# A change to a kernel

A Trainium2 kernel in raw Bass. Each change is traced through the code before it is run; then its result is given, and at the end why.

## The inputs

From the reference program:

~~~python
D_MODEL = 1024
BATCH = 1
SEQ = 512
DEPTH = 2
CHUNK = 64
Q_BLOCK = 128
HEAD_DIM = 64
N_HEADS_TOTAL = D_MODEL // HEAD_DIM
N_HEADS_B = N_HEADS_TOTAL // 4
N_HEADS_A = (N_HEADS_TOTAL - N_HEADS_B) // 2
N_HEADS_C = N_HEADS_TOTAL - N_HEADS_A - N_HEADS_B
DIFF_QK_DIM = HEAD_DIM // 2
DIFF_V_DIM = HEAD_DIM
WIDTH_A = N_HEADS_A * HEAD_DIM
WIDTH_B = N_HEADS_B * DIFF_V_DIM
WIDTH_C = N_HEADS_C * HEAD_DIM
B_QK_WIDTH = N_HEADS_B * 2 * DIFF_QK_DIM
D_MIX = WIDTH_A + WIDTH_B + WIDTH_C
IN_COLS = 3 * WIDTH_A + 2 * B_QK_WIDTH + WIDTH_B + 3 * WIDTH_C
LEFT_CHUNKS = 8
BAND = (LEFT_CHUNKS + 1) * CHUNK
REL_CLIP = 128
D_FF = 2816
NORM_EPS = 1e-6
NEG_INF = -1e30
FFN_RESIDUAL_WEIGHT = 0.5
N_META = 16
GROUP_HEAD_DIM = 64
D_MIX_2 = D_MODEL
ATTN_HEADS = 8
ATTN_HEAD_DIM = 64
D_ATTN = ATTN_HEADS * ATTN_HEAD_DIM
D_CONV = D_MIX_2 // 4
D_SC = D_MIX_2 - D_ATTN - D_CONV
CONV_KERNEL = 31
SC_KERNEL = 3
FFN_KERNEL = 3
RMS_EPS = 1e-6
LN_EPS = 1e-5
D_IN = sum(IN_SPLITS)
def setup_inputs(seed=0):
    out = dict(first_inputs(seed))
    for name, value in second_inputs(seed + 1).items():
        if name != "x":
            out[name + "_2"] = value
    return out
def setup_inputs(seed=0):
    import zlib
    import numpy as np
    out = dict(_drawn_inputs(seed))
    spreads = {}
    factors = {'diff_lambda_q1': 2.984,
     'diff_lambda_k1': 7.104,
     'a_dw_b_2': 4.28,
     'a_ln_g_2': 2.871,
     'a_ln_b_2': 8.0}
    for name, (base, spread) in spreads.items():
        noise = np.random.default_rng([zlib.crc32(name.encode()), seed]).standard_normal(out[name].shape)
        drawn = base * np.exp(spread * noise) if base else spread * noise
        out[name] = __import__('jax').numpy.asarray(drawn.astype(out[name].dtype))
    for name, factor in factors.items():
        out[name] = (out[name] * factor).astype(out[name].dtype)
    return out
~~~

## The kernel

This version passes the check below. Parts that the changes do not touch are left out, as marked.

~~~python
import math
from contextlib import ExitStack
import concourse.bass as bass
from concourse import mybir
F32 = mybir.dt.float32
F32R = mybir.dt.float32r
ALU = mybir.AluOpType
ACT = mybir.ActivationFunctionType
AX = mybir.AxisListType
P = 128
D = 1024
KD = D // P
FF = 2816
KF = FF // P
SEQ = 512
META = 16
LEAD = 4
LAYERS = 2
PAIR = 2 * P
QTM = (SEQ + META) // 2
UP_ITERS = FF // PAIR
UP_GRAN = 4 * UP_ITERS
# ... lines 23 to 59 left out
TAPS = 31
# ... lines 61 to 66 left out
PAR_DWB, PAR_LNG, PAR_LNB, PAR_SUBLN, PAR_SCW = 176, 180, 184, 188, 190
# ... lines 68 to 78 left out
class Stack:
    def __init__(self, n, s, T, off, nh, TW, NT, GL, evf_layer, conv):
        self.n, self.s = n, s
        self.T, self.off = T, off
        self.nh, self.w = nh, T // nh
        self.TW, self.NT = TW, NT
        self.GL = GL
        self.evf_layer = evf_layer
        self.conv = conv
class Ffn:
    def __init__(self, gb, gb2, ev, hb, gate, up, upoff, down):
        self.gb, self.gb2, self.ev, self.hb = gb, gb2, ev, hb
        self.gate, self.up, self.upoff, self.down = gate, up, upoff, down
LAG1 = 2
# ... lines 93 to 98 stand in the diff
    steps = [Step() for s in range(n + LAG1 + 1)]
    for s, st in enumerate(steps):
        st.pv = []
        if s < n:
            st.sc = s
            if s % 4 == 1:
                st.vt = s // 4
        if LAG1 <= s < n + LAG1:
# ... lines 107 to 152 left out
def schedule2():
# ... lines 154 to 169 left out
    last = [("h", PW2 + 1, hf, t) for hf in range(2) for t in range(8)]
# ... lines 171 to 191 left out
KIND = ["F1", "M1", "F1"] * LAYERS + ["M2", "F2"] * LAYERS
LAYER = [g // 3 for g in range(3 * LAYERS)] + [g // 2 for g in range(2 * LAYERS)]
NSTAGES = len(KIND)
LATE = [[2, 3] if k[0] == "M" else [3] for k in KIND]
OFF = [META if k[1] == "1" else 0 for k in KIND[:-1]] + [META - LEAD]
# ... lines 197 to 213 left out
class Chain:
    def __init__(self, eng, sem):
        self.eng, self.sem = eng, sem
# ... lines 217 to 221 left out
    def wait(self):
        self.eng.wait_ge(self.sem, self.base + self.n)
def program(nc, I, out):
    with ExitStack() as ctx:
        def sb(name, shape, dt=F32):
            return ctx.enter_context(nc.sbuf_tensor(name, shape, dt))
        def sem(name):
# ... lines 229 to 238 stand in the diff
        r = sb("r", [P, TM])
        par = sb("par", [P, PAR_COLS])
        ident = sb("ident", [P, P])
        ones = sb("ones", [P, SEQ])
        eps = sb("eps", [P, 1])
        distr = sb("distr", [P, SEQ], F32R)
        strict = sb("strict", [P, P])
        later = sb("later", [P, P])
        bd = sb("bd", [P, P])
        negc = sb("negc", [P, P])
        negr, identr = sb("negr", [P, P], F32R), sb("identr", [P, P], F32R)
# ... lines 250 to 256 left out
        ps = ctx.enter_context(nc.psum_tensor("ps", [P, 8, 512], F32))
# ... lines 258 to 262 left out
        area = ExitStack()
        xout = area.enter_context(nc.sbuf_tensor("xout", [P, 4, D], F32))
        area.close()
        area = ExitStack()
        hhi = area.enter_context(nc.sbuf_tensor("hhi", [P, KF, TM], F32R))
        hlo = area.enter_context(nc.sbuf_tensor("hlo", [P, KF, TM], F32R))
        area.close()
        area = ExitStack()
        def ab(name, shape, dt=F32):
            return area.enter_context(nc.sbuf_tensor(name, shape, dt))
# ... lines 273 to 291 left out
        area = ExitStack()
        skip = ab("m2_skip0", [P, 2 * TM])
        apad = ab("m2_apad", [P, 2, TAPS - 1 + TM])
        aconv = ab("m2_aconv", [P, 2, TM])
        skip = ab("m2_skip1", [P, 9 * TM - 2 * (TAPS - 1 + TM) - 2 * TM])
        scx, scc = ab("m2_scx", [P, 2 + TM]), ab("m2_scc", [P, TM])
        area.close()
        area = ExitStack()
# ... lines 300 to 311 left out
        m2.pt16 = [ab(f"m2_pt16{i}", [2 * META, P]) for i in range(2)]
        m2.ahi = ab("m2_ahi", [P, 2, TM], F32R)
        m2.alo = ab("m2_alo", [P, 2, TM], F32R)
        m2.lsq = ab("m2_lsq", [P, 2, TM])
        m2.lrs = ab("m2_lrs", [P, TM])
        m2.u, m2.e = m2.wf[2][0:8, 0:TM], m2.wf[2][0:8, TM:2 * TM]
        m2.lf, m2.nf = m2.wf[1][0:8, 0:TM], m2.wf[1][0:8, TM:2 * TM]
        m2.nfx = ab("m2_nfx", [P, TM], F32R)
        m2.nmax = [ab(f"m2_nmax{i}", [P, 2]) for i in range(3)]
        m2.sums = [ab(f"m2_sums{i}", [P, 2]) for i in range(3)]
# ... lines 322 to 327 stand in the diff
        area = ExitStack()
        skip = ab("m2_skip", [P, 2 * KD * TM])
        late2 = ab("m2_late", [P, 8, 1024], F32R)
        area.close()
        area = ExitStack()
        skip = ab("first_skip", [P, 2 * 18 * TM])
        raw2 = ab("raw2", [P, 1024])
        prow = [ab(f"prow{i}", [P, P]) for i in range(6)]
        metain = ab("metain", [META, D])
# ... lines 337 to 344 left out
        def semaphores(b):
            s = Record()
            s.weights_landed = [sem(f"{b}_weights_landed{i}") for i in range(2)]
            s.weights_hi = sem(f"{b}_weights_hi")
            s.weights_split = sem(f"{b}_weights_split")
            s.granules_done = sem(f"{b}_granules_done")
            s.hidden_free = sem(f"{b}_hidden_free")
            s.gate_in = sem(f"{b}_gate_in")
            s.silu_done = sem(f"{b}_silu_done")
            s.hidden_done = sem(f"{b}_hidden_done")
            s.hidden_hi = sem(f"{b}_hidden_hi")
            s.hidden_lo = sem(f"{b}_hidden_lo")
# ... lines 357 to 380 left out
            s.y_summed = sem("y_summed")
            s.y_added = sem("y_added")
            return s
        def first_semaphores(b, s):
            s.o_lo_out = sem(f"{b}_o_lo_out")
            s.slopes = sem(f"{b}_slopes")
            s.b_act_steps = sem(f"{b}_b_act_steps")
            s.b_scaled = sem(f"{b}_b_scaled")
# ... lines 389 to 394 stand in the diff
            s.last_tap = sem(f"{b}_last_tap")
            s.forget_in = sem(f"{b}_forget_in")
            s.forget_steps = sem(f"{b}_forget_steps")
            s.forget_sums = sem(f"{b}_forget_sums")
            s.forget_hi = sem(f"{b}_forget_hi")
            s.forget_lo = sem(f"{b}_forget_lo")
            s.half_done = sem(f"{b}_half_done")
# ... lines 402 to 434 left out
        CR = 2
        b1 = Stack(
            n=1, s=first_semaphores("b1",
                                    semaphores("b1")), T=SEQ, off=META, nh=1, TW=P, NT=4, GL=2 * FFN_GRAN + MIX1_GRAN,
            evf_layer=4 * UP_ITERS, conv=False)
        b2 = Stack(
            n=2, s=second_semaphores("b2", semaphores("b2")), T=TM, off=0, nh=2, TW=88, NT=6, GL=FFN_GRAN + MIX2_GRAN,
            evf_layer=2 * UP_ITERS, conv=True)
        last = Stack(
            n=2, s=b2.s, T=LEAD + SEQ, off=META - LEAD, nh=2, TW=b2.TW, NT=b2.NT, GL=b2.GL, evf_layer=b2.evf_layer,
            conv=True)
# ... lines 446 to 449 left out
        def pview(b, bank):
            return ps[:, bank:bank + b.nh, 0:b.w]
        def tview(b, ap):
            return ap.rearrange("p (h w) -> p h w", h=b.nh)
        def gain(col, l, c):
            return par[:, bass.ds(l * KD + (col + c), 1)]
        def load_raw(sp, b, g, slot, src, shape):
            sp.wait_ge(b.s.weights_split, g + 1)
            k, c = shape
            dst = raw[slot][:, 0:k * c].rearrange("p (k c) -> p k c", k=k)
            sp.dma_start(dst, src.rearrange("(k p) c -> p k c", p=P)).then_inc(b.s.weights_landed[slot], 16)
        def split_hi(act, b, g, g2, slot, n=1024, into=None):
            act.wait_ge(b.s.weights_landed[slot], 16 * g2 + 16)
            if into is None:
                act.wait_ge(b.s.granules_done, g + 1)
                into = whi[slot]
            act.activation(into[:, 0:n], raw[slot][:, 0:n], ACT.Copy).then_inc(b.s.weights_hi, 1)
        def split_lo(eng, b, g, slot, n=1024, handover=False, hi=None, lo=None):
            if handover:
                eng.wait_ge(b.s.weights_split, g + CR)
            eng.wait_ge(b.s.weights_hi, g + 1)
            hi, lo = (whi[slot], wlo[slot]) if hi is None else (hi, lo)
            eng.tensor_tensor(lo[:, 0:n], raw[slot][:, 0:n], hi[:, 0:n].bitcast(F32),
                              ALU.subtract).then_inc(b.s.weights_split, 1)
# ... lines 474 to 514 left out
        def part_mm(pe, o, wh, wl, hi, lo, first, last):
            pe.matmul(o, wh, hi, start=first, stop=False)
            pe.matmul(o, wh, lo, start=False, stop=False)
            return pe.matmul(o, wl, hi, start=False, stop=last)
# ... lines 519 to 525 left out
        def pe_pre_sum(pe, g, h):
            c0, w = xcols(g, h)
# ... lines 528 to 538 left out
        def pe_first(pe, b, g, gb, tiles):
# ... lines 540 to 542 left out
            def tile(h, n, t):
                bank, wcol, c, start, stop = t
                t0, w = IN[g][h]
                ws = slice(wcol, wcol + P)
# ... lines 547 to 549 left out
            for h, (t0, w) in enumerate(IN[g]):
                pe.wait_ge(e.out_free, max(OUTS[g] - 1 + h, 0))
                for p in range(4):
                    now = [(n, t) for n in range(2) for t in tiles[n] if t[2] // 2 == p]
                    pe.wait_ge(e.x_hi, 8 * g + 4 * h + p + 1)
                    for n in range(2):
                        if h == 0 and any(n == i and t is tiles[n][0] for i, t in now):
                            pe.wait_ge(b.s.weights_split, gb + n + 1 + CR)
# ... lines 558 to 596 left out
        def act_x_hi(act, g, col, h, p):
            t0, w = IN[g][h]
            c0, _ = xcols(g, h)
# ... lines 600 to 603 left out
        def act_x_square(act, g, h, p):
            c0, w = xcols(g, h)
            act.activation(y[:, 2 * p:2 * p + 2, c0:c0 + w], x[:, 2 * p:2 * p + 2, c0:c0 + w],
                           ACT.Square).then_inc(e.x_squared, 1)
        def dve_x_lo(dve, g, col, h, p):
            t0, w = IN[g][h]
            c0, _ = xcols(g, h)
# ... lines 611 to 617 left out
        def dve_x_sum(dve, g, h, ch):
            c0, w = xcols(g, h)
            dve.wait_ge(e.x_squared, 8 * g + 4 * h + 4)
            for n in (4, 2):
                a = y[:, 0:n, c0:c0 + w]
                ch(dve.tensor_tensor(a, a, y[:, n:2 * n, c0:c0 + w], ALU.add))
                ch.wait()
            dve.tensor_tensor(y[:, 0, c0:c0 + w], y[:, 0, c0:c0 + w], y[:, 1, c0:c0 + w],
                              ALU.add).then_inc(e.x_summed, 1)
        def pool_y(pool, b, g):
            def add(dst, src):
                pool.tensor_tensor(dst, dst, src, ALU.add).then_inc(e.y_summed, 1)
# ... lines 630 to 646 left out
        def act_yevac(act, b, g, m, post_col):
# ... lines 648 to 654 left out
            for o in range(2):
                c = 2 * m + o
                ins = act.activation(tview(b, y[:, c, OFF[g]:OFF[g] + b.T]), pview(b, obank(g, m, o)), ACT.Copy,
                                     scale=gain(post_col, LAYER[g], c))
            ins.then_inc(e.out_free, 1)
        def act_ypart(act, b, g, gb, nq, m, h, post_col):
# ... lines 661 to 664 left out
            else:
                act.wait_ge(b.s.granules_done, gb + nq * (m + 1) + CR)
# ... lines 667 to 670 left out
            b0, step = obank(g, m, 0) + h, obank(g, m, 1) - obank(g, m, 0)
# ... lines 672 to 674 left out
            for o in range(2):
                c = 2 * m + o
                ins = act.activation(y[:, c, y0:y0 + w], ps[:, b0 + o * step, 0:w], ACT.Copy,
                                     scale=gain(post_col, LAYER[g], c))
            ins.then_inc(e.out_free, 1)
        def dve_y_add(dve, g, h):
# ... lines 681 to 684 left out
            for o in range(2):
                dve.wait_ge(e.y_added, 4 * g + 2 * h + o)
                dve.tensor_tensor(a, a, sq[o][:, t0:t0 + w], ALU.add).then_inc(e.y_added, 1)
        def dve_edge(dve, g, ch, factor, nxt, third=None):
            dve_y_add(dve, g, 0)
            for h in range(2):
                t0, w = OUT[g][h]
                c0, _ = ycols(g, h)
# ... lines 693 to 701 left out
                for p in range(4):
                    x2 = x[:, 2 * p:2 * p + 2, c0:c0 + w]
                    ch.wait()
                    dve.tensor_tensor(x2, x2, t2(p), ALU.add).then_inc(e.x_new, 1)
# ... lines 706 to 734 left out
        def sp_ffn(sp, b, l, f, first=False):
# ... lines 736 to 756 left out
        def pe_up_granule(pe, b, l, f, i, q, between=None):
            g = f.gb(l) + 4 * i + q
            pe.wait_ge(b.s.weights_split, g + 1 + CR)
            first = q % 2 == 0
            if first:
                pe.wait_ge(b.s.hidden_free, f.ev(l) + 2 * i + q // 2 + 1)
            apart = isinstance(i, int) and not b.conv
            for o in range(2):
                if o == 1 and between is not None:
                    between()
                for kk in range(4):
                    k = 4 * (q % 2) + kk
                    bank, wcol = 4 * (q // 2) + 2 * o, kk * PAIR + o * P
                    if apart:
                        for h, (t0, w) in enumerate(IN[0]):
                            ins = part_mm(pe, ps[:, bank + h, 0:w], whi[q % 2][:, wcol:wcol + P],
                                          wlo[q % 2][:, wcol:wcol + P], xhi[:, k, t0:t0 + w], xlo[:, k, t0:t0 + w],
                                          False, kk == 3)
                        continue
# ... lines 776 to 781 stand in the diff
                if m == 1 and second is not None:
                    second()
                if m == 2:
                    pe.wait_ge(e.out_free, OUTS[g] + 1)
                for q, kn in enumerate(qs):
                    pe.wait_ge(b.s.weights_split, gb + nq * m + q + 1 + CR)
                    for kk in range(kn):
                        k = 4 * q + kk
# ... lines 790 to 794 left out
                    ins.then_inc(b.s.granules_done, 1)
            pe_late(pe, b, g, gb, [range(4 * q, 4 * q + kn) for q, kn in enumerate(qs)], hi, lo)
        def pe_late(pe, b, g, gb, qs, hi, lo):
# ... lines 798 to 806 left out
            for q in range(whole):
# ... lines 808 to 810 left out
                pe.wait_ge(b.s.weights_split, gb + nq * m + q + 1 + CR)
# ... lines 812 to 815 left out
                ins.then_inc(b.s.granules_done, 1)
            for h in range(2):
                n = 0
                for m in LATE[g]:
                    if h == 0 and not whole:
                        pe.wait_ge(e.out_free, OUTS[g] + m - 1)
                    for q in range(whole, nq):
                        if h == 0:
                            pe.wait_ge(b.s.weights_split, gb + nq * m + q + 1 + CR)
# ... lines 825 to 830 left out
                        if h == 1:
                            ins.then_inc(b.s.granules_done, 1)
                    if h == 0:
                        ins.then_inc(e.part_done, 1)
        def pe_ffn(pe, b, g, f):
            l = LAYER[g]
            tiles = [[(4 * (q // 2) + 2 * o, kk * PAIR + o * P, 4 * (q % 2) + kk, q % 2 + kk == 0, q == 1 and kk == 3)
                      for kk in range(4) for o in range(2)] for q in range(3)]
            pe_first(pe, b, g, f.gb(l), tiles)
# ... lines 840 to 846 stand in the diff
                   lambda: pe.wait_ge(b.s.hidden_free, f.ev(l) + 2 * UP_ITERS + CR))
        def act_ffn(act, b, g, f):
            l = LAYER[g]
            gb = f.gb(l)
            def hi_split(i, q):
                split_hi(act, b, gb + 4 * i + q, f.gb2(l) + 2 * i + q // 2, q % 2)
            def first_tap(i, up):
                for o in range(2):
# ... lines 855 to 860 stand in the diff
                for o in range(2):
                    act.wait_ge(b.s.gate_in, f.hb(l) + 2 * i + o + 1)
                    act.activation(S[2 + o][:, 0:b.T], S[2 + o][:, 0:b.T], ACT.Silu).then_inc(b.s.silu_done, 1)
            def hidden(i):
# ... lines 865 to 870 stand in the diff
                                   S[4 + o][:, 0:b.T], ACT.Copy).then_inc(b.s.hidden_hi, 1)
            hi_split(0, 3)
            split_hi(act, b, gb + 4, f.gb2(l) + 2, 0, into=whi[0])
            act_pre_norm(act, g, 0)
            act_pre_norm(act, g, 1)
# ... lines 876 to 892 stand in the diff
            m, q = divmod(j, nq)
            into = home(g, m, q)[0]
            n = qs[q] * PAIR
            if m not in LATE[g] and not (KIND[g] == "M2" and m == 1):
                split_hi(act, b, gb + j, gb2 + j // 2, j % 2, n)
                return
            if KIND[g][0] == "F":
                act.wait_ge(b.s.granules_done, gb + nq * late + {0: -1, 1: 0, 2: 1, 3: 1, 4: 2, 5: 2}[q] + CR)
            elif m == 1:
                act.wait_ge(b.s.granules_done, gb - (1 - q) + CR)
            elif m == late and q == 0:
                act.wait_ge(b.s.pv_done, (LAYER[g] + 1) * (UNITS1 if b.n == 1 else UNITS2))
            split_hi(act, b, gb + j, gb2 + j // 2, j % 2, n, into)
        def act_out(act, b, g, gb, gb2, qs, first=2):
# ... lines 907 to 909 left out
            def hi_split(j):
                out_hi(act, b, g, gb, gb2, qs, j)
            def next_hi(j):
                if g + 1 < NSTAGES:
                    if j < 2:
                        act.wait_ge(b.s.granules_done, gb + nq * DOWN_PAIRS - 6 + j + 1 + CR)
                    first_hi(act, g + 1, j)
            for j in range(nq * late):
# ... lines 918 to 927 left out
                if j % nq == nq - 1:
                    act.wait_ge(b.s.granules_done, gb + j + 1 + CR)
# ... lines 930 to 966 left out
        def first_hi(act, g, j):
            b = b1 if KIND[g][1] == "1" else b2
            gb, gb2 = GB[KIND_AT[g]], GB2[KIND_AT[g]]
            split_hi(act, b, gb(LAYER[g]) + j, gb2(LAYER[g]) + j // 2, j % 2, into=whi[j])
        def first_lo(dve, g, j):
            b = b1 if KIND[g][1] == "1" else b2
            split_lo(dve, b, GB[KIND_AT[g]](LAYER[g]) + j, j % 2, hi=whi[j], lo=wlo[j])
        def next_lo(dve, g, j):
            b = b1 if KIND[g][1] == "1" else b2
            split_lo(dve, b, GB[KIND_AT[g]](LAYER[g]) + j, j % 2, handover=(g == 0 and j == 3))
        def dve_ffn(dve, b, g, f, ch):
            l = LAYER[g]
# ... lines 979 to 984 stand in the diff
                                      ALU.mult).then_inc(b.s.up_in, 1)
                dve.wait_ge(b.s.up_in, 2 * f.hb(l) + 4 * i + 2 * up + 2)
                dve.sem_inc(b.s.hidden_free, 1)
                for k in (1, 0):
                    for o in range(2):
                        c_ = S[2 + 2 * up + o][:, 0:b.T]
                        if k:
                            dve.wait_ge(b.s.last_tap, 2 * f.hb(l) + 4 * i + 2 * up + o + 1)
                        ins = dve.scalar_tensor_tensor(out=c_, in0=S[o][:, k:k + b.T],
                                                       scalar=tap(l, k, 2 * i + o, up),
                                                       in1=c_, op0=ALU.mult, op1=ALU.add)
# ... lines 996 to 999 left out
                    if k or up:
                        ch.wait()
            def gate(i):
                dve.wait_ge(b.s.granules_done, gb + 4 * i + 2 + CR)
                if b.conv:
                    return conv(i, 0)
                for o in range(2):
                    ins = dve.tensor_tensor(tview(b, S[2 + o][:, 0:b.T]), pview(b, 2 * o), tview(b, r[:, 0:b.T]),
                                            ALU.mult).then_inc(b.s.gate_in, 1)
                dve.wait_ge(b.s.gate_in, f.hb(l) + 2 * i + 2)
                dve.sem_inc(b.s.hidden_free, 1)
            def up(i):
                dve.wait_ge(b.s.granules_done, gb + 4 * i + 4 + CR)
# ... lines 1013 to 1018 stand in the diff
                            ch(dve.tensor_tensor(S[4 + o][:, 0:b.T].rearrange("p (h w) -> p h w", h=2),
# ... lines 1020 to 1029 stand in the diff
                    dve.tensor_tensor(S[4 + o][:, 0:b.T], S[4 + o][:, 0:b.T], S[2 + o][:, 0:b.T],
                                      ALU.mult).then_inc(b.s.hidden_done, 1)
                for o in range(2):
                    dve.wait_ge(b.s.hidden_hi, f.hb(l) + 2 * i + o + 1)
                    h = bass.ds(2 * i + o, 1)
                    dve.tensor_tensor(hlo[:, h, 0:b.T].rearrange("p a t -> p (a t)"), S[4 + o][:, 0:b.T],
                                      hhi[:, h, 0:b.T].rearrange("p a t -> p (a t)").bitcast(F32),
                                      ALU.subtract).then_inc(b.s.hidden_lo, 1)
            dve.wait_ge(e.norm_made, pre(g, 1))
            if b.conv:
# ... lines 1040 to 1060 stand in the diff
            for j in range(first, DOWN_PAIRS * nq):
                hi, lo = home(g, *divmod(j, nq))
                split_lo(dve, b, gb + j, j % 2, qs[j % nq] * PAIR, handover=(qs is OUT_Q and j == 2), hi=hi, lo=lo)
            if KIND[g][1] == "1" and g + 1 < NSTAGES and KIND[g + 1][1] == "2":
                dve.wait_ge(b1.s.weights_split, LAYERS * b1.GL + CR)
                dve.sem_inc(b2.s.weights_split, CR)
            factor = 0.5 if KIND[g] == "F1" else 1.0
            if g + 1 == NSTAGES:
# ... lines 1069 to 1074 left out
        def act_first(act):
# ... lines 1076 to 1084 left out
            act.sem_inc(b1.s.weights_landed[0], 16)
            act.activation(whi[2][:, :], raw2[:, :], ACT.Copy).then_inc(b1.s.weights_hi, 1)
# ... lines 1087 to 1093 left out
        def ffn1(which):
            g0 = 0 if which == 0 else FFN_GRAN + MIX1_GRAN
            return Ffn(
                gb=lambda l: l * b1.GL + g0,
                gb2=lambda l: l * (b1.GL // 2) + g0 // 2,
                ev=lambda l: l * b1.evf_layer + 2 * UP_ITERS * which, hb=lambda l: l * 2 * KF + KF * which,
# ... lines 1100 to 1134 left out
        def pe_mix1(pe, l):
# ... lines 1136 to 1139 left out
            def gtile(g, t):
                if t == 0:
                    pe.wait_ge(s.weights_split, mgb(l) + g + 1 + CR)
# ... lines 1143 to 1145 left out
                if t == 7:
                    ins.then_inc(s.granules_done, 1)
            def otile(g, t):
                q = g - 24
                o, kk = (t // 4, t % 4) if q == 0 else (t % 2, t // 2)
                if t == 0:
                    pe.wait_ge(s.weights_split, mgb(l) + g + 1 + CR)
# ... lines 1153 to 1162 left out
                if t == 7:
                    ins.then_inc(s.granules_done, 1)
# ... lines 1165 to 1250 left out
        def act_mix1(act, l):
# ... lines 1252 to 1255 left out
            def hi_split(g):
                split_hi(act, b, mgb(l) + g, mgb2(l) + g // 2, g % 2)
# ... lines 1258 to 1310 left out
            for n_step, st in enumerate(STEPS1):
# ... lines 1312 to 1334 left out
                if st.extra is not None:
                    for c in range(2):
                        act.wait_ge(s.transposed, TE + TEV1["x", c] + 1)
                        act.activation(m1.rb[:, c, :], ps[:, 2, :], ACT.Ln, bias=eps[:, :],
                                       scale=1.0 / 64).then_inc(s.transposed_out, 1)
                    act.wait_ge(s.transposed_out, TE + TEV1["x", 1] + 2)
                    act.activation(m1.rb[:, :, :], m1.rb[:, :, :], ACT.Exp, scale=-0.5).then_inc(s.b_act_steps, 1)
                if n_step == B_NORM + 2:
                    act.wait_ge(s.b_scaled, l + 1)
                    for c in range(2):
                        ins = act.activation(m1.ohi[:, 3 + c, :], m1.ob[:, c, :], ACT.Copy,
                                             scale=par[:, bass.ds(l + PAR_SUBLN, 1)])
                    ins.then_inc(s.b_hi, 1)
            act_out(act, b, sub, mgb(l) + 24, mgb2(l) + 12, OUT_Q)
        def dve_mix1(dve, l, ch):
# ... lines 1350 to 1437 left out
            for n_step, st in enumerate(STEPS1):
                last = n_step - 1 if 0 < n_step <= UNITS1 else None
# ... lines 1440 to 1471 left out
        fg = Ffn(
            gb=lambda l: l * b2.GL + MIX2_GRAN,
            gb2=lambda l: l * (b2.GL // 2) + MIX2_GRAN // 2,
            ev=lambda l: l * b2.evf_layer, hb=lambda l: l * KF,
# ... lines 1476 to 1483 left out
        def sp_mix2(sp, l):
            for g in range(OUT2):
# ... lines 1486 to 1488 left out
                c0 = COLS2[col2(g)]
# ... lines 1490 to 1511 left out
        def pe_mix2(pe, l):
# ... lines 1513 to 1605 left out
            def ptrans(u, h, n_step):
# ... lines 1607 to 1610 left out
                if h == 0:
                    bank, c0 = tail_bank(qb)
# ... lines 1613 to 1619 left out
            def pv(u):
# ... lines 1621 to 1626 left out
                c0 = P * max(qb - 1, 0)
# ... lines 1628 to 1704 left out
        def act_mix2(act, l):
# ... lines 1706 to 1710 left out
            def hi_split(g):
                split_hi(act, b, g2b(l) + g, g2b2(l) + g // 2, g % 2, n_of(g))
# ... lines 1713 to 1789 left out
            def inverse(k):
# ... lines 1791 to 1794 left out
                act.activation(tview(b, dst), pview(b, SUMS_BANK), ACT.Ln,
                               bias=lneps[:, :] if k == "variance" else eps[:, :],
                               scale=1.0 / 256 if k == "variance" else 1.0 / 64).then_inc(s.sums_read, 1)
                act.wait_ge(s.sums_read, XE + SUMS2.index(k) + 2)
                act.activation(dst, dst, ACT.Exp, scale=-0.5).then_inc(s.norm_made, 1)
            def hi(c):
                act.wait_ge(s.head_scaled, l * 8 + HEADS_ORDER.index(c) + 1)
                act.activation(m2.ohi[:, c, :], y[:, c, :], ACT.Copy,
                               scale=gain(PAR_HEADG, l, c)).then_inc(s.head_hi, 1)
# ... lines 1804 to 1806 left out
            for n_step, st in enumerate(STEPS2):
# ... lines 1808 to 1848 left out
                if n_step == LN_STEP + 3:
                    act.wait_ge(s.ln_scaled, l + 1)
                    for c in range(2):
                        ins = act.activation(aconv[:, c, :], aconv[:, c, :], ACT.Silu,
                                             bias=par[:, bass.ds(l * 2 + (PAR_LNB + c), 1)],
                                             scale=par[:, bass.ds(l * 2 + (PAR_LNG + c), 1)])
# ... lines 1855 to 2047 left out
        KIND_AT = ["f1", "m1", "f2"] * LAYERS + ["m2", "f"] * LAYERS
        PRE = {"f1": PAR_FF1PRE, "m1": PAR_MIXPRE, "f2": PAR_FF2PRE, "m2": PAR_MIXPRE2, "f": PAR_FFPRE2}
        POST = {"f1": PAR_FF1POST, "m1": PAR_MIXPOST, "f2": PAR_FF2POST, "m2": PAR_MIXPOST2, "f": PAR_FFPOST2}
        GB = {"f1": f1.gb, "m1": mgb, "f2": f2.gb, "m2": g2b, "f": fg.gb}
# ... lines 2052 to 2058 left out
        PSIZE = [96, 106, 124, 88, 88, 88]
        PCOL = [0, 96, 202, 326, 414, 502]
# ... lines 2061 to 2113 left out
        def dve_setup(dve, ch):
# ... lines 2115 to 2124 left out
            def copies(h, ps_):
                for p in ps_:
                    dve.wait_ge(s_xt, 4 * h + p + 1)
                    c0, w = xcols(0, h)
# ... lines 2129 to 2214 left out
        def pe_params(pe):
# ... lines 2216 to 2222 left out
            for i in range(1, 6):
                n_ = PSIZE[i]
                c0 = PCOL[i] - PSIZE[0]
# ... lines 2226 to 2332 left out
~~~

## The check

Each version is built for the chip and then run in the instruction-level simulator with its race detector on. The run must end, and the outputs must be finite and agree with the reference within bounds. A version can fail by a data race, a semaphore race, a deadlock, NaN or inf, wrong values, a read of memory that it has not written, or a refusal by the build. The simulator fills memory that was never written with NaN and refuses most reads of bytes that still belong to an earlier tile. The race detector takes semaphore waits and drains, with what follows from them, as order. Queue order serves between TensorE's matmuls and transposes, except in the row-tile case below; on another engine it does not order a compute instruction's write after an earlier compute instruction's read, whatever the distance. It also counts as data races, when nothing orders them, two engines on one PSUM bank and 32-partition quadrant, reads included; two matmuls from different row tiles of one tiling mode into one bank and quadrant; and two Pool instructions in which different Q7 cores both read or both write the same 16 partitions, the cores being counted from each operand's start partition. A wait on an engine's compute instruction covers its earlier compute instructions. Most reads of SBUF or PSUM bytes last written under another tensor's name are refused, padding included.

## Change 1, to the kernel above

~~~diff
--- before.py
+++ after.py
@@ -93,6 +93,8 @@
 OUT_FILL = [3, 2, 2, 2, 2, 1]
 OUT_TILES = [(24, t) for t in range(8)] + [(25, t) for t in range(4)]
 B_NORM = 24
+STRASSEN_GRAN = 2 * (UP_ITERS - 1) + 1
+EARLY = UP_ITERS - 1
 DEFER1 = (27, 30)
 def schedule1():
     n = UNITS1
@@ -229,10 +231,15 @@
             return ctx.enter_context(nc.semaphore(name))
         TM = SEQ + META
         x = sb("x", [P, KD, TM])
+        with nc.sbuf_tensor("thi", [P, 4, KD // 2, SEQ // 2], F32R) as thi:
+            pass
         y = sb("y", [P, KD, TM])
         xhi, xlo = sb("xhi", [P, KD, TM], F32R), sb("xlo", [P, KD, TM], F32R)
         raw = [sb(f"raw{i}", [P, 1024]) for i in range(2)]
-        whi = [sb(f"whi{i}", [P, 1024], F32R) for i in range(3)]
+        whi = [sb(f"whi{i}", [P, 1024], F32R) for i in range(2)]
+        with nc.sbuf_tensor("wsum", [P, 1024], F32) as wsum:
+            pass
+        whi.append(sb("whi2", [P, 1024], F32R))
         wlo = [sb(f"wlo{i}", [P, 1024], F32R) for i in range(3)]
         SS = sb("S", [P, 6, TM + META])
         S = [SS[:, i, :] for i in range(6)]
@@ -322,6 +329,24 @@
         m2.inv = [ab(f"m2_inv{i}", [P, 2]) for i in range(3)]
         area.close()
         area = ExitStack()
+        skip = ab("strassen_skip0", [P, EARLY * TM])
+        tlo = ab("tlo", [P, 4, KD // 2, SEQ // 2], F32R)
+        sumhi = [ab(f"sumhi{i}", [P, 1024], F32R) for i in range(2)]
+        area.close()
+        area = ExitStack()
+        skip = ab("strassen_skip1", [P, 2 * KF * TM + 416])
+        sumlo = [ab("sumlo0", [P, 1024], F32R), wlo[2]]
+        area.close()
+        area = ExitStack()
+        skip = ab("strassen_skip2", [P, EARLY * TM])
+        tsum = ab("tsum", [P, 4, KD // 2, SEQ // 2])
+        area.close()
+        area = ExitStack()
+        skip = ab("strassen_skip3", [P, KF * TM])
+        hf = ab("hf", [P, KF, TM])
+        area.close()
+        xg = hf[:, 4:4 + KD, 0:SEQ]
+        area = ExitStack()
         skip = ab("m1_skip", [P, 2 * KD * SEQ + 8 * SEQ])
         late1 = ab("m1_late", [P, 8, 1024], F32R)
         area.close()
@@ -389,6 +414,13 @@
             s.b_hi = sem(f"{b}_b_hi")
             s.b_lo = sem(f"{b}_b_lo")
             s.dve_steps = sem(f"{b}_dve_steps")
+            s.x_scaled = sem(f"{b}_x_scaled")
+            s.t_made = sem(f"{b}_t_made")
+            s.t_hi = sem(f"{b}_t_hi")
+            s.t_lo = sem(f"{b}_t_lo")
+            s.sums_made = sem(f"{b}_sums_made")
+            s.sums_hi = sem(f"{b}_sums_hi")
+            s.sums_split = sem(f"{b}_sums_split")
             return s
         def second_semaphores(b, s):
             s.up_in = sem(f"{b}_up_in")
@@ -776,6 +808,37 @@
                     ins = tile_mm(pe, b, bank, q % 2, wcol,
                                   xhi[:, k, :], xlo[:, k, :], first and kk == 0, not first and kk == 3)
             ins.then_inc(b.s.granules_done, 1)
+        def pe_strassen(pe, b, l, f, i, q):
+            n = f.hb(l) // KF
+            pe.wait_ge(b.s.weights_split, f.gb(l) + 4 * i + q + 1 + CR)
+            pe.wait_ge(b.s.sums_split, STRASSEN_GRAN * n + 2 * i + q - 3)
+            pe.wait_ge(b.s.t_lo, 4 * n + 4)
+            if q == 2:
+                pe.wait_ge(b.s.hidden_free, f.ev(l) + 2 * i + 2)
+            hw = SEQ // 2
+            def w(kk, o):
+                c = kk * PAIR + o * P
+                return whi[q % 2][:, c:c + P], wlo[q % 2][:, c:c + P]
+            def ws(j, a):
+                c = j * PAIR + a * P
+                return sumhi[q % 2][:, c:c + P], sumlo[q % 2][:, c:c + P]
+            def xs(c, h):
+                return xhi[:, c, h * hw:h * hw + hw], xlo[:, c, h * hw:h * hw + hw]
+            def ts(j, kp):
+                return thi[:, j, kp, :], tlo[:, j, kp, :]
+            for a in range(2):
+                kp = 2 * (q - 2) + a
+                for bank, h, first, last, wt, mv in (
+                        (4, 0, True, True, w(2 * a, 0), xs(2 * kp, 0)),
+                        (5, 1, True, False, w(2 * a + 1, 0), xs(2 * kp + 1, 0)),
+                        (7, 0, True, False, ws(3, a), xs(2 * kp + 1, 1)),
+                        (7, 1, False, True, w(2 * a + 1, 1), ts(3, kp)),
+                        (6, 0, True, False, ws(0, a), ts(0, kp)),
+                        (5, 0, False, True, ws(1, a), ts(1, kp)),
+                        (6, 1, False, True, ws(2, a), ts(2, kp))):
+                    ins = part_mm(pe, ps[:, bank, h * hw:h * hw + hw], *wt, *mv,
+                                  q == 2 and a == 0 and first, q == 3 and a == 1 and last)
+            ins.then_inc(b.s.granules_done, 1)
         def pe_out(pe, b, g, gb, qs, hi, lo, ready=None, second=None, begun=0):
             nq = len(qs)
             for m in range(begun, LATE[g][0]):
@@ -840,7 +903,7 @@
             pe_up_granule(pe, b, l, f, 0, 3, lambda: pe_pre_sum(pe, g, 1))
             with pe.Fori(1, UP_ITERS) as i:
                 for q in range(4):
-                    pe_up_granule(pe, b, l, f, i, q)
+                    (pe_up_granule if q < 2 or b.conv else pe_strassen)(pe, b, l, f, i, q)
             pe.wait_ge(b.s.hidden_free, f.ev(l) + 2 * UP_ITERS - 1 + CR)
             pe_out(pe, b, g, f.gb(l) + UP_GRAN, DOWN_Q, hhi, hlo,
                    lambda k: pe.wait_ge(b.s.hidden_lo, f.hb(l) + k + 1),
@@ -855,6 +918,25 @@
                     act.wait_ge(b.s.up_in, 2 * f.hb(l) + 4 * i + 2 * up + o + 1)
                     act.activation(S[2 + 2 * up + o][:, 0:b.T], S[o][:, 2:2 + b.T], ACT.Copy,
                                    scale=tap(l, 2, 2 * i + o, up)).then_inc(b.s.last_tap, 1)
+            n = f.hb(l) // KF
+            def sums_hi(count, q):
+                act.wait_ge(b.s.sums_made, count)
+                act.activation(sumhi[q % 2][:, :], wsum[:, :], ACT.Copy).then_inc(b.s.sums_hi, 1)
+            def hidden_hi(k):
+                act.wait_ge(b.s.hidden_done, f.hb(l) + k + 1)
+                h = bass.ds(k, 1)
+                act.activation(hhi[:, h, 0:b.T].rearrange("p a t -> p (a t)"),
+                               hf[:, h, 0:b.T].rearrange("p a t -> p (a t)"),
+                               ACT.Copy).then_inc(b.s.hidden_hi, 1)
+            def x_scaled():
+                for c in range(KD):
+                    ins = act.activation(xg[:, c, :], x[:, c, OFF[g]:OFF[g] + SEQ], ACT.Copy,
+                                         scale=gain(PRE[KIND_AT[g]], l, c))
+                ins.then_inc(b.s.x_scaled, 1)
+            def t_hi():
+                act.wait_ge(b.s.t_made, n + 1)
+                for j in range(4):
+                    act.activation(thi[:, j, :, :], tsum[:, j, :, :], ACT.Copy).then_inc(b.s.t_hi, 1)
             def silu(i):
                 if b.conv:
                     first_tap(i, 0)
@@ -865,6 +947,11 @@
                 if b.conv:
                     first_tap(i, 1)
                 hi_split(i + 1, 2)
+                if not b.conv:
+                    sums_hi(STRASSEN_GRAN * n + 2 * i + 1, 2)
+                    if not isinstance(i, int):
+                        hidden_hi(i - 1)
+                    return
                 for o in range(2):
                     act.wait_ge(b.s.hidden_done, f.hb(l) + 2 * i + o + 1)
                     act.activation(hhi[:, bass.ds(2 * i + o, 1), 0:b.T].rearrange("p a t -> p (a t)"),
@@ -876,17 +963,30 @@
             if g == 0:
                 act.wait_ge(s_lam, 1)
                 act.activation(lam_e[:, :, :], lam_s[:, :, :], ACT.Exp).then_inc(s_lam, 1)
-            silu(0)
-            hi_split(1, 1)
+            if not b.conv:
+                x_scaled()
+                hi_split(1, 1)
+                silu(0)
+                t_hi()
+            else:
+                silu(0)
+                hi_split(1, 1)
             hidden(0)
             if g == 0:
                 act_constants(act)
             with act.Fori(1, UP_ITERS) as i:
                 hi_split(i, 3)
+                if not b.conv:
+                    sums_hi(STRASSEN_GRAN * n + 2 * i, 3)
                 silu(i)
                 hi_split(i + 1, 0)
                 hi_split(i + 1, 1)
                 hidden(i)
+            if not b.conv:
+                act.wait_ge(b.s.granules_done, gb + UP_GRAN + CR)
+                act.wait_ge(b.s.sums_split, STRASSEN_GRAN * (n + 1))
+                for k in range(EARLY, KF):
+                    hidden_hi(k)
             act_out(act, b, g, gb + UP_GRAN, f.gb2(l) + UP_GRAN // 2, DOWN_Q, 3)
         def out_hi(act, b, g, gb, gb2, qs, j):
             nq, late = len(qs), LATE[g][0]
@@ -979,6 +1079,67 @@
             gb = f.gb(l)
             def lo_split(i, q):
                 split_lo(dve, b, gb + 4 * i + q, q % 2)
+            n = f.hb(l) // KF
+            def sums_split(i, q, count):
+                v = raw[q % 2][:, :].rearrange("p (a k o c) -> p a k o c", a=2, k=2, o=2)
+                a11, a12, a21, a22 = v[:, :, 0, 0, :], v[:, :, 1, 0, :], v[:, :, 0, 1, :], v[:, :, 1, 1, :]
+                s4 = wsum[:, :].rearrange("p (j a c) -> p j a c", j=4, a=2)
+                dve.wait_ge(b.s.weights_landed[q % 2], 16 * (f.gb2(l) + 2 * i + q // 2) + 16)
+                if q == 3:
+                    dve.wait_ge(b.s.sums_split, count - 1)
+                elif not isinstance(i, int):
+                    dve.wait_ge(b.s.sums_split, count - 1)
+                ch(dve.tensor_tensor(s4[:, 0, :, :], a21, a22, ALU.add))
+                ch(dve.tensor_tensor(s4[:, 2, :, :], a11, a21, ALU.subtract))
+                ch.wait()
+                ch(dve.tensor_tensor(s4[:, 1, :, :], s4[:, 0, :, :], a11, ALU.subtract))
+                ch.wait()
+                dve.tensor_tensor(s4[:, 3, :, :], a12, s4[:, 1, :, :], ALU.subtract).then_inc(b.s.sums_made, 1)
+                lo_split(i, q)
+                dve.wait_ge(b.s.sums_hi, count)
+                dve.tensor_tensor(sumlo[q % 2][:, :], wsum[:, :], sumhi[q % 2][:, :].bitcast(F32),
+                                  ALU.subtract).then_inc(b.s.sums_split, 1)
+            def combine():
+                hw = SEQ // 2
+                def both(bank):
+                    return ps[:, bank, :].rearrange("p (a t) -> p a t", a=2)
+                flat = SS[:, :, :].rearrange("p i t -> p (i t)")
+                u = S[1][:, 0:SEQ].rearrange("p (a t) -> p a t", a=2)
+                c0, step = 4 * (TM + META) + hw, TM + META - hw
+                cross = flat[:, c0:c0 + 2 * step].rearrange("p (a t) -> p a t", a=2)[:, :, 0:hw]
+                p1 = S[1][:, 0:hw]
+                ch(dve.tensor_copy(p1, ps[:, 4, 0:hw]))
+                ch.wait()
+                ch(dve.tensor_tensor(SS[:, 0:5:4, 0:hw], both(5), p1.unsqueeze(1).to_broadcast([P, 2, hw]), ALU.add))
+                ch.wait()
+                ch(dve.tensor_tensor(u, both(6), S[0][:, 0:hw].unsqueeze(1).to_broadcast([P, 2, hw]), ALU.add))
+                ch.wait()
+                ch(dve.tensor_tensor(cross, both(7), u, ALU.add))
+                ch(dve.tensor_tensor(S[5][:, hw:2 * hw], ps[:, 6, 0:hw], u[:, 1, :], ALU.add))
+                ch.wait()
+            def hidden_lo(k):
+                dve.wait_ge(b.s.hidden_hi, f.hb(l) + k + 1)
+                dve.tensor_tensor(hlo[:, bass.ds(k, 1), 0:b.T].rearrange("p a t -> p (a t)"),
+                                  hf[:, bass.ds(k, 1), 0:b.T].rearrange("p a t -> p (a t)"),
+                                  hhi[:, bass.ds(k, 1), 0:b.T].rearrange("p a t -> p (a t)").bitcast(F32),
+                                  ALU.subtract).then_inc(b.s.hidden_lo, 1)
+            def t_sums():
+                v = xg.rearrange("p (k a) t -> p k a t", a=2)
+                hw = SEQ // 2
+                b11, b12, b21, b22 = v[:, :, 0, 0:hw], v[:, :, 0, hw:], v[:, :, 1, 0:hw], v[:, :, 1, hw:]
+                t = tsum
+                dve.wait_ge(b.s.x_scaled, n + 1)
+                ch(dve.tensor_tensor(t[:, 0, :, :], b12, b11, ALU.subtract))
+                ch(dve.tensor_tensor(t[:, 2, :, :], b22, b12, ALU.subtract))
+                ch.wait()
+                ch(dve.tensor_tensor(t[:, 1, :, :], b22, t[:, 0, :, :], ALU.subtract))
+                ch.wait()
+                dve.tensor_tensor(t[:, 3, :, :], b21, t[:, 1, :, :], ALU.subtract).then_inc(b.s.t_made, 1)
+            def t_lo():
+                for j in range(4):
+                    dve.wait_ge(b.s.t_hi, 4 * n + j + 1)
+                    dve.tensor_tensor(tlo[:, j, :, :], tsum[:, j, :, :], thi[:, j, :, :].bitcast(F32),
+                                      ALU.subtract).then_inc(b.s.t_lo, 1)
             def conv(i, up):
                 for o in range(2):
                     dve.tensor_tensor(tview(b, S[o][:, 2:2 + b.T]), pview(b, 4 * up + 2 * o), tview(b, r[:, 0:b.T]),
@@ -1013,6 +1174,9 @@
                 if b.conv:
                     conv(i, 1)
                 else:
+                    if not isinstance(i, int):
+                        combine()
+                        dve.sem_inc(b.s.hidden_free, 1)
                     for o in range(2):
                         if isinstance(i, int):
                             w = b.T // 2
@@ -1020,10 +1184,20 @@
                                                  ps[:, 4 + 2 * o:6 + 2 * o, 0:w],
                                                  r[:, 0:b.T].rearrange("p (h w) -> p h w", h=2), ALU.mult))
                             continue
-                        ch(dve.tensor_tensor(tview(b, S[4 + o][:, 0:b.T]), pview(b, 4 + 2 * o),
-                                             tview(b, r[:, 0:b.T]), ALU.mult))
+                        ch(dve.tensor_tensor(S[4 + o][:, 0:b.T], S[4 + o][:, 0:b.T], r[:, 0:b.T], ALU.mult))
                     ch.wait()
-                    dve.sem_inc(b.s.hidden_free, 1)
+                    if isinstance(i, int):
+                        dve.sem_inc(b.s.hidden_free, 1)
+                if not b.conv:
+                    sums_split(i + 1, 2, STRASSEN_GRAN * n + 2 * i + 1)
+                    for o in range(2):
+                        dve.wait_ge(b.s.silu_done, f.hb(l) + 2 * i + o + 1)
+                        dve.tensor_tensor(hf[:, bass.ds(2 * i + o, 1), 0:b.T].rearrange(
+                            "p a t -> p (a t)"), S[4 + o][:, 0:b.T], S[2 + o][:, 0:b.T],
+                            ALU.mult).then_inc(b.s.hidden_done, 1)
+                    if not isinstance(i, int):
+                        hidden_lo(i - 1)
+                    return
                 lo_split(i + 1, 2)
                 for o in range(2):
                     dve.wait_ge(b.s.silu_done, f.hb(l) + 2 * i + o + 1)
@@ -1040,21 +1214,31 @@
                 for o in range(2):
                     ch(dve.memset(S[o][:, 0:2], 0.0))
             gate(0)
+            if not b.conv:
+                t_sums()
             lo_split(1, 1)
+            if not b.conv:
+                t_lo()
             up(0)
             if g == 0:
                 dve_constants(dve, ch)
-            per = 6 if b.conv else 2
+            per = 6 if b.conv else 13
             with dve.Fori(1, UP_ITERS) as i:
                 base, n0 = ch.base, ch.n
                 ch.base = base + (i - 1) * per
-                lo_split(i, 3)
+                if b.conv:
+                    lo_split(i, 3)
+                else:
+                    sums_split(i, 3, STRASSEN_GRAN * n + 2 * i)
                 gate(i)
                 lo_split(i + 1, 0)
                 lo_split(i + 1, 1)
                 up(i)
                 assert ch.n == n0 + per, ch.n - n0
             ch.base, ch.n = base, n0 + per * (UP_ITERS - 1)
+            if not b.conv:
+                for k in range(EARLY, KF):
+                    hidden_lo(k)
             dve_out(dve, b, g, gb + UP_GRAN, DOWN_Q, ch, 3)
         def dve_out(dve, b, g, gb, qs, ch, first=2):
             nq = len(qs)
~~~

### Trace

1. Hunks in order.
   - Constants: `STRASSEN_GRAN = 21`, `EARLY = 10` (UP_ITERS = 11, KF = 22).
   - `thi` (16384 B) is laid over `y` (16896 B), and `wsum` over `whi[2]`.
   - Area views, in floats from the area base: `tlo` and `tsum` at 5280..9376, `sumhi` at 9376..11424, `sumlo[0]` at 23648..24672, `hf` at 11616 (exactly `hlo`), `xg` = rows 4..11 of `hf`. `sumlo[1]` is `wlo[2]`.
   - Seven semaphores on b1.
   - `pe_strassen` writes banks 4..7 for q = 2, 3 in the loop.
   - ACT gets `x_scaled`, `t_hi`, `sums_hi`, `hidden_hi`. `hi_split(1, 1)` moves ahead of `silu(0)`.
   - DVE gets `sums_split`, `combine`, `t_sums`, `t_lo`, `hidden_lo`. `per` becomes 13.

2. Is the algebra right? In `raw`, the k,o order gives a11=(k0,o0), a12=(k1,o0), a21=(k0,o1), a22=(k1,o1). `s4` holds S1=a21+a22, S2=S1-a11, S3=a11-a21, S4=a12-S2. `t` holds T1=b12-b11, T2=b22-T1, T3=b22-b12, and slot 3 = b21-T2, the negated T4. PE puts P1=a11·b11 in bank 4 h0, P2=a12·b21 in 5 h1, P6=S2·T2 in 5 h0, P5 in 6 h0, P7 in 6 h1, P3=S4·b22 in 7 h0, and -P4 in 7 h1. The k index is 2kp = 4(q-2)+2a, agreeing with `k = 4 * (q % 2) + kk`. The product list is complete.

3. Does `combine` assemble them? S[0]=P6+P1=U2 and S[4][0:256]=P2+P1=C11. u=[P5+U2, P7+U2]. `cross` starts at 4*544+256 with step 288, so its second row begins at 5*544, which is S[5] column 0. It gets P3+P5+U2=C12 and -P4+P7+U2=C21. S[5][256:512]=P5+U3=C22. The slice ends at 3008 of 3264. Each DVE op has a single PSUM tensor input, as the PSUM page of the Trainium skill requires. `u` overwrites `p1` only after `ch.wait()`. The values are right.

4. Do the start flags lose a partial sum? For q=2, a=0, bank 5 h1 comes with start and clears the bank. Then 5 h0 comes without start, finds clear bits and overwrites. Banks 6 and 7 behave likewise, bank 4 has one group. The PSUM page states that one first matmul per bank and disjoint columns is a valid idiom. For q=3 there are no starts and everything adds. Stale bits from the previous i are cleared by the q=2 starts.

5. Semaphore counts. `sums_split(1, 2, 21n+1)`, then i=1: (1,3) has 21n+2 and (2,2) has 21n+3. At i=5 they are 10 and 11, at i=10 they are 20 and 21. PE waits 2i+q-3: i=1 gives 1 and 2, i=10 gives 19 and 20. The 21st is made from down granule 2 in raw[0], loaded under `gb2 + 22 + 1`, and read by nobody. It is real data, 1024 columns as far as `n = qs[q] * PAIR` and six down granules for KF=22 suggest. The next call starts at 21(n+1), so the totals agree.

6. Does the DVE chain count hold? `sums_split(i,3)` has 3, `combine` 1+1+1+2=5, the r multiply 2, and `sums_split(i+1,2)` 3. The sum 13 equals `per`.

7. Can `wsum` or `sumhi` be overwritten early? DVE rewrites `wsum` after `wait_ge(sums_split, count-1)`; the instruction behind that increment followed `wait_ge(sums_hi)`, so ACT's read is over. ACT writes `sumhi[0]` for (i+1,2) after `hi_split(i+1,2)`, which waits for granule (i+1,0), later than (i,2). For q=3 the wait is for granule (i,1), later than (i-1,3). `sumlo` comes after `sums_hi`, so it inherits these. The first `wsum` write over `whi[2]` is in `up(0)`, after four granules are done. At the end, ACT's `wait_ge(sums_split, 21(n+1))` precedes any later `whi[2]` write.

8. Is `raw` refilled while sums read it? The four sums come before `lo_split` on DVE, and `weights_split` is raised by the latter; a wait on it covers the earlier ones. The landing wait is the same number ACT uses.

9. Overlays in the hidden area. During the loop ACT writes hhi rows 0..9, ending at float 5280, where `tlo` begins. Rows 10..21 wait for `gb + UP_GRAN + CR` and all sums. `hlo` is subtracted in place from `hf` row by row after `hidden_hi`, which already read `hf`. `xg` rows 4..11 are first overwritten at i=2; DVE's reads of them precede `t_made`, which was followed by `t_hi` waits. `tlo` over `tsum` is in place too, one j at a time, behind `t_hi`. Names agree at every printed read: `hf` is read as `hf`, `tsum` as `tsum`.

10. `thi` over `y`. DVE's gate waited for `norm_made` of both halves, so the squares in `y` have been summed by PE. ACT writes `thi` after `t_made`. `y` is written again only after down granules complete, hence after the Strassen matmuls. Readers of `y` in later stages take columns written as `y`. What the left-out pool lines read cannot be seen; the x chain into the norm orders them.

11. WAR on S inside DVE: `hf = S[4]*S[2]` reads, later `combine` writes S[4] and gate writes S[2]. `hidden_lo(i-1)` covers only row i-1, so it does not close this. The next `sums_split(i,3)` has `ch.wait()` on an instruction after the multiply, before gate. That wait covers the read.

12. Deadlock in the opening? ACT: x_scaled, hi_split(1,1), silu(0), t_hi. DVE: gate(0), t_sums (needs x_scaled), lo_split(1,1), t_lo (needs t_hi), up(0). `hi_split(1,1)` needs granule (0,3), which needs neither silu nor t. gate(0) needs PE and `norm_made`, which ACT raises before x_scaled. There is no cycle.

13. Deadlock in the loop or end? At i=10, `hi_split(11,2)` waits for down granule 0, which needs hidden_lo of k=0..3 (made in iterations 1..4) and gate(10)'s release. Granule 46 needs rows up to 11; ACT makes them after up granule 43 and sum 21, neither of which needs granule 46. `hidden_hi(i-1)` finds 2i rows or more done. It drains.

14. PSUM banks: gate reads 0 and 2 under its release, `combine` reads 4..7, then `sem_inc(hidden_free)` after `ch.wait()`. PE's q=2 waits `ev + 2i + 2`. The up(0) path keeps its inc after the read.

15. `sumlo[0]` at 23648 lies past `hlo`'s end 23232. Which live data sits there in stage 0 (lines 337 to 344) is left out, as is the full SBUF total; neither can be closed here.

16. Weighing: no fault in the printed lines. The riskiest new access is ACT's `hhi` rows 10..21 over `tlo` and `sumhi`, closed by `act.wait_ge(b.s.granules_done, gb + UP_GRAN + CR)` with the sums wait. The remaining risk is the unseen occupant of `sumlo[0]`'s bytes. The forecast is a pass.

Verdict before the run: it passes the check (chance of passing: 77 in 100).

### Result

The version passed the check. It also gave the right result on a Trainium2 chip.

## Why change 1 passed

A near version was refused by the build:

~~~text
AssertionError: tensor_tensor: in0 and in1 cannot both be in PSUM; an instruction reads at most one non-scalar input from PSUM (copy one to SBUF first)
  line 2446, in _: dve_ffn(dve, b1, 3 * l, f1, ch)
  line 1216, in dve_ffn: up(i)
  line 1158, in up: combine()
  line 1092, in combine: ch(dve.tensor_tensor(SS[:, 0:5:4, 0:hw], ps[:, 4, 0:hw].unsqueeze(1).to_broadcast([P, 2, hw]), both(5),
~~~

From that version to this one (the hunks that bear on the fault; 11 others are left out):

~~~diff
--- before.py
+++ after.py
@@ -1080,5 +1098,5 @@
                 lo_split(i, q)
                 dve.wait_ge(b.s.sums_hi, count)
-                dve.tensor_tensor(sumlo[q % 2][:, :], wsum, sumhi[q % 2][:, :].bitcast(F32),
+                dve.tensor_tensor(sumlo[q % 2][:, :], wsum[:, :], sumhi[q % 2][:, :].bitcast(F32),
                                   ALU.subtract).then_inc(b.s.sums_split, 1)
             def combine():
@@ -1173,6 +1193,6 @@
                     for o in range(2):
                         dve.wait_ge(b.s.silu_done, f.hb(l) + 2 * i + o + 1)
-                        dve.tensor_tensor(hlo[:, bass.ds(2 * i + o, 1), 0:b.T].rearrange(
-                            "p a t -> p (a t)").bitcast(F32), S[4 + o][:, 0:b.T], S[2 + o][:, 0:b.T],
+                        dve.tensor_tensor(hf[:, bass.ds(2 * i + o, 1), 0:b.T].rearrange(
+                            "p a t -> p (a t)"), S[4 + o][:, 0:b.T], S[2 + o][:, 0:b.T],
                             ALU.mult).then_inc(b.s.hidden_done, 1)
                     if not isinstance(i, int):
~~~

The easiest place to break is `combine`, where four banks of Strassen products are added. The deciding rule, in the message, is that an instruction "reads at most one non-scalar input from PSUM". The PSUM page says the same: trn2 reads a second PSUM input as zeros and reports nothing.

The near version added `ps[:, 4, 0:hw]` (broadcast) to `both(5)`, which is bank 5, in one `tensor_tensor`. The build stopped exactly there. Here `ch(dve.tensor_copy(p1, ps[:, 4, 0:hw]))` moves P1 into `S[1]`, `ch.wait()` orders it, and the add takes `both(5)` with the SBUF `p1`. The later adds pair `both(6)` with `S[0]`, `both(7)` with `u`, and bank 6 with `u[:, 1, :]`, so each has one PSUM input.

The copy is one more counted instruction. A trip now makes 3 + 5 + 2 + 3 = 13, which matches `per = 6 if b.conv else 13` and the assert on `ch.n`.

The printed hunks of the near diff show two other edits: `wsum` becomes `wsum[:, :]`, and the bitcast view of `hlo` becomes the named tensor `hf`. The old add is seen only in the message and the new one only in change 1; 11 hunks are left out. The near version never got past the build, so what the other edits prevent was not run.

The trace in hindsight. The forecast was right. Step 3 decided it: it saw that every DVE op in `combine` has a single PSUM input, which is the near version's fault. Step 6 recounts to 13, and step 4's start order holds: in the banks that two groups share, 5 h1, 6 h0 and 7 h0 start and the other halves do not. Step 5's last counts, 20 and 21 made against 19 and 20 awaited, are right too. Steps 5, 10 and 15 rested partly on left-out lines: the down granule sizes, the Pool reads of `y`, and the occupant of the bytes of `sumlo[0]` with the space total. The pass settles those doubts for the checker, and the chip's right result supports them there.

To carry over. When PSUM partial products are combined on the Vector engine, check that each `tensor_tensor` takes at most one input from PSUM. Where a copy to SBUF is added for this, check its wait and the per-trip instruction count.
